# A change to a kernel

A Trainium2 kernel in Tile. Each change is traced through the code before it is run; then its result is given, and at the end why.

## The inputs

From the reference program:

~~~python
D_MODEL = 2048
BATCH = 1
SEQ = 256
DEPTH = 1
N_MIXERS = 3
D_FF = 4 * D_MODEL
D_PLE = 256
NORM_EPS = 1e-6
LN_EPS = 1e-5
NEG = -1e30
NSA_HEADS = 16
NSA_KV_HEADS = 4
NSA_HPG = NSA_HEADS // NSA_KV_HEADS
NSA_HEAD_DIM = D_MODEL // NSA_HEADS
NSA_CMP_LEN = 32
NSA_CMP_STRIDE = 16
NSA_CMP_HIDDEN = NSA_HEAD_DIM
NSA_SEL_LEN = 64
NSA_SEL_TOPK = 16
NSA_SEL_LOCAL = 2
NSA_WINDOW = 512
NSA_Q_BLOCK = 32
NSA_FORCE = 1e9
NSA_IN_WIDTH = NSA_HEADS * NSA_HEAD_DIM + 6 * NSA_KV_HEADS * NSA_HEAD_DIM + 3 * NSA_HEADS
CONV_WIDTH = 31
CONV_INNER = D_MODEL
GLA_HEADS = 4
GLA_DK = D_MODEL // 2 // GLA_HEADS
GLA_DV = D_MODEL // GLA_HEADS
GLA_GATE_RANK = 16
GLA_GATE_NORM = 16.0
GLA_CHUNK = 64
GLA_IN_WIDTH = 2 * GLA_HEADS * GLA_DK + 2 * GLA_HEADS * GLA_DV + GLA_GATE_RANK
N_MIXERS_2 = 4
HEAD_DIM = 64
N_HEADS = D_MODEL // HEAD_DIM
N_KV_HEADS = N_HEADS // 4
GQA_GROUP = N_HEADS // N_KV_HEADS
WINDOW = 128
Q_BLOCK = 128
DIFF_HEADS = D_MODEL // (2 * HEAD_DIM)
def setup_inputs(seed=0):
    out = dict(first_inputs(seed))
    for name, value in second_inputs(seed + 1).items():
        if name != "x":
            out[name + "_2"] = value
    return out
def setup_inputs(seed=0):
    import zlib
    import numpy as np
    out = dict(_drawn_inputs(seed))
    spreads = {}
    factors = {'norm_mix': 6.166,
     'norm_ffn': 9.225,
     'norm_ple': 200.0,
     'nsa_cmp_pos_k': 22.749,
     'nsa_cmp_pos_v': 35.265,
     'swa_sinks_2': 3.333,
     'p': 8.0,
     'ple_w_proj': 8.0,
     'ple_w_gate': 8.0}
    for name, (base, spread) in spreads.items():
        noise = np.random.default_rng([zlib.crc32(name.encode()), seed]).standard_normal(out[name].shape)
        drawn = base * np.exp(spread * noise) if base else spread * noise
        out[name] = __import__('jax').numpy.asarray(drawn.astype(out[name].dtype))
    for name, factor in factors.items():
        out[name] = (out[name] * factor).astype(out[name].dtype)
    return out
~~~

## The kernel

This version passes the check below. Parts that the changes do not touch are left out, as marked.

~~~python
import math
import numpy as np
import concourse.bass as bass
from concourse import mybir
F32 = mybir.dt.float32
F32R = mybir.dt.float32r
AF = mybir.ActivationFunctionType
ALU = mybir.AluOpType
P = 128
S = 256
D = 2048
KD = D // P
NEG = -1e30
EPS = 1e-6
G = 4
CMP_L = 32
CMP_STRIDE = 16
N_CMP = 15
NSA_SCALE = 128 ** -0.5
SWA_HEADS = 32
SWA_SCALE = 0.125
BUCKETS = 32
BAND = 383
BANDP = 384
# ... lines 25 to 30 stand in the diff
W_SPLIT = 4
V_MIX, V_FFN, V_PLE, V_FIN = 0, 16, 32, 48
V_G2 = 64
V_CONV = 128
V_POSK = V_CONV + 3 * 88
V_POSV = V_POSK + CMP_L
# ... lines 37 to 39 left out
NV = V_W2V + P
# ... lines 41 to 43 left out
C_CVALID = 544
NC_ = 576
# ... lines 46 to 54 stand in the diff
        j, i = divmod(t, 4)
        for h in (8 * j + i, 8 * j + 4 + i):
            cols.extend(range(64 * h, 64 * h + 64))
    return np.asarray(cols)
def _conv_tiles(q):
    return [(i, NFF2 + i) for i in range(q * QUART, (q + 1) * QUART)]
# ... lines 61 to 104 stand in the diff
    pad = -n % 16
    flat = np.concatenate(out + [np.zeros((pad, P, P), np.float32)])
    return np.ascontiguousarray(flat.reshape(-1, 16, P, P).transpose(0, 2, 1, 3)).reshape(-1, P, 16 * P)
def _cols(v):
    return v.reshape(-1, P).T
def _vectors(a):
    out = np.empty((P, NV), np.float32)
    for at, name in ((V_MIX, "norm_mix"), (V_FFN, "norm_ffn"), (V_PLE, "norm_ple")):
        out[:, at : at + 16] = _cols(a[name][0])
    out[:, V_FIN : V_FIN + 16] = _cols(a["norm_final"])
    out[:, V_G2 : V_G2 + 64] = _cols(a["norm_g_2"][0])
    out[:, V_CONV : V_CONV + 264] = _cols(a["ffn_conv_2"][0])
    out[:, V_POSK : V_POSK + CMP_L] = a["nsa_cmp_pos_k"][0].T
    out[:, V_POSV : V_POSV + CMP_L] = a["nsa_cmp_pos_v"][0].T
    heads = [h for t in range(16) for h in (8 * (t // 4) + t % 4,) * 2 + (8 * (t // 4) + 4 + t % 4,) * 2]
    out[:, V_SINK : V_SINK + 64] = a["swa_sinks_2"][0][heads][None, :]
# ... lines 121 to 126 stand in the diff
    c[:, C_ONE : C_ONE + P] = 1.0
    i = np.arange(P)
    c[:, C_MASK + P : C_MASK + 2 * P] = np.where(i[None, :] <= i[:, None], 0.0, NEG)
    end = np.arange(16) * CMP_STRIDE + CMP_L - 1
    for qb in range(2):
        ok = (end[None, :] <= (i + qb * P)[:, None]) & (np.arange(16) < N_CMP)[None, :]
# ... lines 133 to 141 left out
    band = np.zeros((BUCKETS, 2 * BANDP), np.float32)
    band[bucket, np.arange(BANDP)] = 1.0 / SWA_SCALE
    band[:, BANDP:] = np.where(seen, 0.0, NEG)[None, :]
    return c, band
class Weights:
    def __init__(self, nc, pool, src):
        self.nc, self.pool, self.src = nc, pool, src
        self.n = src.shape[0]
        self.at = self.n_dma = self.n_split = 0
        self.raw, self.hi, self.lo = {}, {}, {}
    def load(self, upto, engine=None):
        while self.n_dma < min(upto, self.n):
            c = self.n_dma
            t = self.pool.tile([P, 16 * P], F32, tag="w_raw", name=f"w_raw{c}", bufs=W_RAW)
            half = UNIT * P
# ... lines 157 to 163 left out
    def split(self, upto):
        nc = self.nc
        while self.n_split < min(upto, 2 * self.n):
            u = self.n_split
            self.load(u // 2 + 1)
# ... lines 169 to 176 stand in the diff
                self.raw.pop(u // 2)
                self.load(u // 2 + 1 + W_RAW)
    def take(self, n=1):
        u, o = divmod(self.at, UNIT)
        assert o + n <= UNIT
        if o == 0:
            self.split(u + 1 + LOOK)
            self.hi.pop(u - 1, None)
            self.lo.pop(u - 1, None)
        self.at += n
        s = slice(o * P, (o + n) * P)
        return self.hi[u][:, s], self.lo[u][:, s]
class Program:
    def __init__(self, tc, ins, out):
        self.tc, self.nc, self.ins, self.out = tc, tc.nc, ins, out
        self.uid = 0
    def tile(self, pool, shape, dtype, tag, bufs=1):
        self.uid += 1
        return pool.tile(shape, dtype, tag=tag, name=f"{tag}_{self.uid}", bufs=bufs)
    def tmp(self, tag, bufs=2, shape=(P, S), dtype=F32):
        return self.tile(self.base, list(shape), dtype, tag, bufs)
    def ps_mm(self):
        return self.tile(self.psum, [P, 512], F32, "mm", 2)
    def ps_att(self):
        return self.tile(self.psum, [P, 512], F32, "att", 6)
    def slot(self, i, dtype):
        pool = self.base if i < 16 else self.pool_y if i < 24 else self.pool_z
        return self.tile(pool, [P, 512], dtype, f"slot{i}")
    def vec(self, col):
        return self.vecs[:, col : col + 1]
    def mm(self, ps, xs):
        nc, n = self.nc, len(xs)
        for i, x in enumerate(xs):
# ... lines 210 to 224 stand in the diff
        nc.scalar.activation(t, ps[:, S : 2 * S], AF.Copy)
        z = self.tmp("z", 4) if out is None else out
        nc.vector.tensor_tensor(z, ps[:, :S], t, op=ALU.add)
        return z
    def split(self, hi, lo, src, gain=None):
        nc = self.nc
        if gain is None:
            nc.scalar.activation(hi, src, AF.Copy)
            nc.vector.tensor_tensor(lo, src, hi.bitcast(F32), op=ALU.subtract)
        else:
            nc.scalar.activation(hi, src, AF.Copy, scale=gain)
            nc.vector.scalar_tensor_tensor(lo, src, gain, hi.bitcast(F32), op0=ALU.mult, op1=ALU.subtract)
    def split512(self, dst, src, gain=None):
        self.split(dst[:, :S], dst[:, S : 2 * S], src, gain)
    def add_square(self, acc, src, first):
        nc = self.nc
        if first:
            nc.gpsimd.tensor_tensor(acc, src, src, op=ALU.mult)
        else:
# ... lines 244 to 262 stand in the diff
        nc.vector.reciprocal(r, y)
        a = self.tmp("rs_a", 2, (P, 2))
        nc.vector.tensor_tensor(a, r, r, op=ALU.mult)
        nc.vector.tensor_tensor(a, a, ve, op=ALU.mult)
        nc.vector.tensor_scalar(a, a, -0.5, 1.5, op0=ALU.mult, op1=ALU.add)
# ... lines 268 to 279 stand in the diff
        return out
    def build(self):
        tc, nc, ins = self.tc, self.nc, self.ins
        self.base = tc.alloc_tile_pool(name="base", bufs=1)
        self.psum = tc.alloc_tile_pool(name="psum", bufs=1, space=bass.MemoryType.PSUM)
        self.dram = tc.alloc_tile_pool(name="dram", bufs=1, space=bass.MemoryType.DRAM)
        self.w = Weights(nc, self.base, ins["w"])
        self.vecs = self.tile(self.base, [P, NV], F32, "vecs")
        cst = self.tile(self.base, [P, NC_], F32, "cst")
        self.ident = cst[:, C_ID : C_ID + P]
        self.ones = cst[:, C_ONE : C_ONE + P]
# ... lines 291 to 297 stand in the diff
        self.w.load(1)
        for i in range(1, 8):
            nc.sync.dma_start(x0[i], ins["x"][:, 2 * i : 2 * i + 2])
# ... lines 301 to 306 stand in the diff
        for k in range(KD):
            src = x0[k // 2][:, k % 2]
            if k % 4 == 0 and k < 12:
                self.w.split(k // 4 + 1)
            x = self.slot(k, F32R)
            self.split512(x, src, self.vec(V_MIX + k))
# ... lines 313 to 320 left out
        for pool in (self.pool_z, self.pool_y, self.dram, self.psum, self.base):
            pool.release()
# ... lines 323 to 348 stand in the diff
            vlo[name] = self.tile(pool, [P, 2, 512], F32R, f"vlo_{name}")
            ps_v[name] = [self.ps_att(), self.ps_att()]
            self.mm_rows(ps_v[name], xs)
# ... lines 352 to 358 stand in the diff
        ps = self.ps_att()
        hi, lo = self.w.take(8)
        hi, lo = (a[:, : 48 * KD].rearrange("p (k c) -> p k c", k=KD) for a in (hi, lo))
        for b in range(2):
            o_ps = ps[:, 48 * b : 48 * (b + 1)]
            for k in range(KD):
                xh, xl = xs[k][:, b * P : (b + 1) * P], xs[k][:, S + b * P : S + (b + 1) * P]
# ... lines 366 to 369 left out
        for b in range(2):
            nc.scalar.activation(gates[:, b].rearrange("p h c -> p (h c)"), ps[:, 48 * b : 48 * (b + 1)],
                                 AF.Sigmoid, scale=rc[:, b : b + 1])
        def project(out):
            ps = self.ps_mm()
            self.mm(ps, xs)
            z = self.total(ps)
            if out is None:
# ... lines 378 to 409 stand in the diff
            ps0, ps1 = self.ps_att(), [self.ps_att(), self.ps_att()]
            for h in range(2):
                q = qs[2 * i + h]
# ... lines 413 to 496 left out
        def values(i):
# ... lines 498 to 516 left out
            both = ps.rearrange("p (h t) -> p h t", h=2)
# ... lines 518 to 520 left out
        def after():
            nonlocal step
            for f, i in todo.pop(step, []):
                f(i)
# ... lines 525 to 595 stand in the diff
        nc.vector.tensor_tensor(z, ps[:, :60], t, op=ALU.add)
        h = self.tile(pool, [P, 60], F32, f"ch_{name}")
        nc.scalar.activation(h, z, AF.Silu)
        ps = self.ps_att()
        if name == "k":
            nc.tensor.matmul(ps[:, :60], lhsT=self.vecs[:, V_W2K : V_W2K + P], rhs=h, start=True, stop=True)
            src = ps[:, :60].rearrange("p (g n) -> p g n", g=G)
            self.split(kc[:, 0, :, :N_CMP], kc[:, 1, :, :N_CMP], src)
        else:
            for g in range(G):
                nc.tensor.matmul(ps[:N_CMP, g * P : (g + 1) * P], lhsT=h[:, g * N_CMP : (g + 1) * N_CMP],
# ... lines 607 to 646 stand in the diff
        self.pool_z = tc.alloc_tile_pool(name="slots_z", bufs=1)
# ... lines 648 to 687 stand in the diff
        rb = None
        for j in range(4):
# ... lines 690 to 704 stand in the diff
        vh = self.tile(pool, [P, 2, 4, 192], F32R, "vh")
        vl = self.tile(pool, [P, 2, 4, 192], F32R, "vl")
        for t in (vh, vl):
            nc.gpsimd.memset(t[:, :, :, 64:128].bitcast(F32), 0.0)
        ps_v = [self.ps_att(), self.ps_att()]
        self.mm_rows(ps_v, xs)
        for b in range(2):
            src = ps_v[b].rearrange("p (j a d) -> p j a d", j=4, a=2)
# ... lines 713 to 715 left out
        o, qs, sm, pt = {}, {}, {}, {}
# ... lines 717 to 768 left out
        def values(t):
# ... lines 770 to 772 left out
            first = True
            for b in range(2):
                for h in range(2):
                    dst = ps[:, b * P : S]
                    n = S - b * P
                    c = slice(h * n, (h + 1) * n)
                    ph, pl = (h0, l0) if b == 0 else (h1, l1)
                    v_h, v_l = (v[:, b, j, 64 * h : 64 * h + P] for v in (vh, vl))
                    nc.tensor.matmul(dst, lhsT=v_h, rhs=ph[:, c], start=first, stop=False)
# ... lines 782 to 788 stand in the diff
        def after():
            nonlocal step
            for f, i in todo.pop(step, []):
                f(i)
            step += 1
        for t in range(16):
            ps = self.ps_mm()
            self.mm(ps, xs)
            z = self.total(ps)
# ... lines 798 to 849 stand in the diff
            nc.vector.scalar_tensor_tensor(c, u[:, 1 : S + 1], w[1], c, op0=ALU.mult, op1=ALU.add)
            nc.vector.scalar_tensor_tensor(c, u[:, :S], w[0], c, op0=ALU.mult, op1=ALU.add)
            return c
        def hidden(i, ps_g, ps_v):
            cg, cv = conv(ps_g, i), conv(ps_v, NFF2 + i)
            sg = self.tmp("sg", 2)
            nc.scalar.activation(sg, cg, AF.Silu)
            h = self.tmp("hz", 2)
            nc.vector.tensor_tensor(h, sg, cv, op=ALU.mult)
            hs[i] = self.tile(pool, [P, 512], F32R, "h", QUART + 3)
            self.split512(hs[i], h)
        def up(pairs):
            for g, _ in pairs:
                ps = [self.ps_mm(), self.ps_mm()]
# ... lines 864 to 917 stand in the diff
    import concourse.tile as tile
    from concourse.bass_utils import run_bass_kernel_spmd
    a = {k: np.asarray(v) for k, v in inputs.items()}
# ... lines 921 to 926 stand in the diff
        "band": band,
        "table": np.ascontiguousarray(a["rel_bias_table_2"]),
# ... lines 929 to 931 left out
    ins = {
# ... lines 933 to 942 stand in the diff
~~~

## The check

Each version is built for the chip and then run in the instruction-level simulator with its race detector on. The run must end, and the outputs must be finite and agree with the reference within bounds. A version can fail by a data race, a semaphore race, a deadlock, NaN or inf, wrong values, a read of memory that it has not written, or a refusal by the build. The simulator fills memory that was never written with NaN and refuses most reads of bytes that still belong to an earlier tile. Tile gives a tile its slot at its first write; tiles of one tag take their slots in the order in which the code first writes them, while other ready work may be reordered; a deadlock over slots is found when the kernel is built.

## Change 1, to the kernel above

~~~diff
--- before.py
+++ after.py
@@ -25,6 +25,8 @@
 NFF1 = 64
 NFF2 = 44
 QUART = NFF2 // 4
+COLS = 512
+NG = D // COLS
 UNIT = 8
 LOOK = 2
 W_RAW = 3
@@ -46,9 +48,9 @@
 def _m_major(w):
     k, m = w.shape
     return w.reshape(k // P, P, m // P, P).transpose(2, 0, 1, 3).reshape(-1, P, P)
-def _k_major(w):
+def _g_major(w):
     k, m = w.shape
-    return w.reshape(k // P, P, m // P, P).transpose(0, 2, 1, 3).reshape(-1, P, P)
+    return w.reshape(k // P, P, m // COLS, COLS // P, P).transpose(2, 0, 3, 1, 4).reshape(-1, P, P)
 def _swa_order():
     cols = []
     for t in range(16):
@@ -61,44 +63,45 @@
 def _stream(a):
     w = a["nsa_w_in"][0]
     kv = {n: w[:, 2048 + 512 * i : 2560 + 512 * i] for i, n in enumerate(("kc", "vc", "ks", "vs", "kw", "vw"))}
-    out = [_k_major(kv["vs"]), _k_major(kv["vw"])]
+    out = [_g_major(kv["vs"]), _g_major(kv["vw"])]
     gates = w[:, 5120:5168].reshape(KD, P, 48).transpose(1, 0, 2).reshape(P, 6, P)
     out += [gates.transpose(1, 0, 2), np.zeros((2, P, P), np.float32)]
-    out += [_m_major(kv["kc"]), _m_major(kv["vc"])]
-    for g in range(G):
-        out.append(_m_major(kv["ks"][:, g * P : (g + 1) * P]))
-        out.append(_m_major(kv["kw"][:, g * P : (g + 1) * P]))
-        if g == 0:
-            out.append(a["nsa_cmp_w1_k"][0].reshape(CMP_L, P, P))
-            out.append(a["nsa_cmp_w1_v"][0].reshape(CMP_L, P, P))
-        out.append(_m_major(w[:, g * 512 : (g + 1) * 512]))
-    w = a["nsa_w_out"][0]
-    out += [_m_major(w[:1536]), _m_major(w[1536:])]
+    tiles = [_m_major(kv[n]).reshape(G, KD, P, P) for n in ("kc", "vc", "ks", "kw")]
+    q = _m_major(w[:, :2048]).reshape(4 * G, KD, P, P)
+    w1k, w1v = (a[f"nsa_cmp_w1_{n}"][0].reshape(4, CMP_L // 4, P, P) for n in "kv")
+    out += list(tiles[0])
+    for c in range(4):
+        out += [tiles[1][c], w1k[c]]
+    for c, t in enumerate((tiles[2][0], tiles[3][0], q[0], q[1])):
+        out += [t, w1v[c]]
+    out += list(q[2:4])
+    for g in range(1, G):
+        out += [tiles[2][g], tiles[3][g], *q[4 * g : 4 * g + 4]]
+    out.append(_g_major(a["nsa_w_out"][0]))
     for h in range(2):
         out.append(_m_major(a["ffn_w1"][0][:, h * 4096 : (h + 1) * 4096]))
-        out.append(_m_major(a["ffn_w2"][0][h * 4096 : (h + 1) * 4096]))
-    gate = _m_major(a["ple_w_gate"][0]).reshape(KD, KD, P, P)
-    proj = _m_major(a["ple_w_proj"][0]).reshape(KD, 2, P, P)
+        out.append(_g_major(a["ffn_w2"][0][h * 4096 : (h + 1) * 4096]))
+    gate = _g_major(a["ple_w_gate"][0]).reshape(NG, -1, P, P)
+    proj = _g_major(a["ple_w_proj"][0]).reshape(NG, -1, P, P)
     out.append(np.concatenate([gate, proj], axis=1).reshape(-1, P, P))
     w = a["swa_w_in_2"][0]
     order = _swa_order()
     out.append(_m_major(w[:, 2048:2560]))
-    out.append(_k_major(w[:, 2560:3072]))
+    out.append(_g_major(w[:, 2560:3072]))
     out.append(_m_major(w[:, :2048][:, order]))
-    w = a["swa_w_out_2"][0][order]
-    out += [_m_major(w[:1536]), _m_major(w[1536:])]
+    out.append(_g_major(a["swa_w_out_2"][0][order]))
     up = a["ffn_w_up_2"][0].reshape(KD, P, 2 * NFF2, P)
     down = a["ffn_w_down_2"][0]
     def ups(pairs):
         return up[:, :, [m for pair in pairs for m in pair]]
     first = _conv_tiles(0)
-    out.append(ups(first[:4]).transpose(0, 2, 1, 3).reshape(-1, P, P))
-    out.append(ups(first[4:]).transpose(2, 0, 1, 3).reshape(-1, P, P))
+    out.append(ups(first[:2]).transpose(0, 2, 1, 3).reshape(-1, P, P))
+    out.append(ups(first[2:]).transpose(2, 0, 1, 3).reshape(-1, P, P))
     for q in range(4):
         nxt = _conv_tiles(q + 1) if q < 3 else []
         if nxt:
             out.append(ups(nxt[:1]).transpose(2, 0, 1, 3).reshape(-1, P, P))
-        out.append(_m_major(down[q * QUART * P : (q + 1) * QUART * P]))
+        out.append(_g_major(down[q * QUART * P : (q + 1) * QUART * P]))
         if nxt:
             out.append(ups(nxt[1:]).transpose(2, 0, 1, 3).reshape(-1, P, P))
     n = sum(len(b) for b in out)
@@ -121,6 +124,8 @@
     out[:, V_W2K : V_W2K + P] = a["nsa_cmp_w2_k"][0]
     out[:, V_W2V : V_W2V + P] = a["nsa_cmp_w2_v"][0]
     return out
+def _rows(a):
+    return np.stack([a["norm_final"], a["norm_g_2"][0, 1], a["norm_g_2"][0, 3]])
 def _constants():
     c = np.zeros((P, NC_), np.float32)
     c[:, C_ID : C_ID + P] = np.eye(P)
@@ -169,8 +174,10 @@
             raw = self.raw[u // 2][:, (u % 2) * UNIT * P : (u % 2 + 1) * UNIT * P]
             hi = self.pool.tile([P, UNIT * P], F32R, tag="w_hi", name=f"w_hi{u}", bufs=W_SPLIT)
             lo = self.pool.tile([P, UNIT * P], F32R, tag="w_lo", name=f"w_lo{u}", bufs=W_SPLIT)
-            nc.scalar.activation(hi, raw, AF.Copy)
-            nc.vector.tensor_tensor(lo, raw, hi.bitcast(F32), op=ALU.subtract)
+            half = UNIT * P // 2
+            for c in (slice(0, half), slice(half, 2 * half)) if u == 0 else (slice(0, 2 * half),):
+                nc.scalar.activation(hi[:, c], raw[:, c], AF.Copy)
+                nc.vector.tensor_tensor(lo[:, c], raw[:, c], hi[:, c].bitcast(F32), op=ALU.subtract)
             self.hi[u], self.lo[u] = hi, lo
             self.n_split += 1
             if u % 2:
@@ -210,15 +217,15 @@
             hi, lo = self.w.take()
             nc.tensor.matmul(ps, lhsT=hi, rhs=x, start=i == 0, stop=False)
             nc.tensor.matmul(ps[:, S:], lhsT=lo, rhs=x[:, :S], start=False, stop=i == n - 1)
-    def mm_rows(self, ps, xs):
+    def mm_rows(self, ps, xs, first=True, last=True):
         nc, n = self.nc, len(xs)
         for i, x in enumerate(xs):
             hi, lo = self.w.take(4)
             for b in range(2):
                 xh, xl = x[:, b * P : (b + 1) * P], x[:, S + b * P : S + (b + 1) * P]
-                nc.tensor.matmul(ps[b], lhsT=xh, rhs=hi, start=i == 0, stop=False)
+                nc.tensor.matmul(ps[b], lhsT=xh, rhs=hi, start=first and i == 0, stop=False)
                 nc.tensor.matmul(ps[b], lhsT=xh, rhs=lo, start=False, stop=False)
-                nc.tensor.matmul(ps[b], lhsT=xl, rhs=hi, start=False, stop=i == n - 1)
+                nc.tensor.matmul(ps[b], lhsT=xl, rhs=hi, start=False, stop=last and i == n - 1)
     def total(self, ps, out=None):
         nc = self.nc
         t = self.tmp("t", 3)
@@ -244,19 +251,26 @@
             sq = self.tmp("sq", 2)
             nc.gpsimd.tensor_tensor(sq, src, src, op=ALU.mult)
             nc.gpsimd.tensor_tensor(acc, acc, sq, op=ALU.add)
-    def mean_square(self, acc, ps=None):
+    def mean_square(self, acc):
         nc = self.nc
-        ps = self.ps_att() if ps is None else ps
+        ps = self.ps_att()
         for b in range(2):
             nc.tensor.matmul(ps[:, 2 * b : 2 * b + 2], lhsT=acc[:, b * P : (b + 1) * P],
                              rhs=self.ones[:, :2], start=True, stop=True)
         v = self.tmp("ms", 4, (P, 2))
-        nc.vector.tensor_scalar(v, ps[:, 0:4:2], 1.0 / D, None, op0=ALU.mult)
+        nc.vector.tensor_scalar(v, ps[:, 0:4:2], 1.0 / D, EPS, op0=ALU.mult, op1=ALU.add)
         return v
-    def rsqrt(self, v):
+    def row_squares(self, acc, src):
+        junk = self.tile(self.base, [P, COLS], F32, "junk")
+        self.nc.scalar.activation(junk, src, AF.Square, accum_out=acc)
+    def row_mean(self, acc, eps=EPS):
         nc = self.nc
-        ve = self.tmp("rs_v", 2, (P, 2))
-        nc.vector.tensor_scalar(ve, v, EPS, None, op0=ALU.add)
+        v = self.tmp("ms", 4, (P, 2))
+        nc.vector.tensor_reduce(v, acc, axis=mybir.AxisListType.X, op=ALU.add)
+        nc.vector.tensor_scalar(v, v, 1.0 / D, eps, op0=ALU.mult, op1=ALU.add)
+        return v
+    def rsqrt(self, ve):
+        nc = self.nc
         y = self.tmp("rs_y", 2, (P, 2))
         nc.scalar.activation(y, ve, AF.Sqrt)
         r = self.tmp("rs_r", 2, (P, 2))
@@ -268,12 +282,27 @@
         out = self.tmp("rs_o", 4, (P, 2))
         nc.vector.tensor_tensor(out, r, a, op=ALU.mult)
         return out
-    def spread(self, col, tag, ps=None):
+    def columns(self, rows, g, at, gain):
+        nc = self.nc
+        out = []
+        for k0 in (0, 2):
+            ps = self.ps_mm()
+            for kk in range(2):
+                for b in range(2):
+                    c = kk * S + b * P
+                    nc.tensor.transpose(ps[:, c : c + P], rows[b][:, (k0 + kk) * P : (k0 + kk + 1) * P], self.ident)
+            for kk in range(2):
+                k = 4 * g + k0 + kk
+                x = self.slot(at + k, F32R)
+                self.split512(x, ps[:, kk * S : (kk + 1) * S], self.vec(gain + k))
+                out.append(x)
+        return out
+    def spread(self, col, tag):
         nc = self.nc
         diag = self.tmp("diag", 1, (P, 2, P))
         for b in range(2):
             nc.vector.tensor_scalar(diag[:, b], self.ident, col[:, b : b + 1], None, op0=ALU.mult)
-        ps = self.ps_att() if ps is None else ps
+        ps = self.ps_att()
         nc.tensor.matmul(ps[:, :S], lhsT=self.ones, rhs=diag.rearrange("p b t -> p (b t)"), start=True, stop=True)
         out = self.tmp(tag, 1)
         nc.scalar.activation(out, ps[:, :S], AF.Copy)
@@ -291,7 +320,7 @@
         self.mask = cst[:, C_MASK : C_MASK + S]
         self.cmask = cst[:, C_CMASK : C_CMASK + 32].rearrange("p (b n) -> p b n", b=2)
         self.cvalid = cst[:, C_CVALID : C_CVALID + 32].rearrange("p (b n) -> p b n", b=2)
-        nc.scalar.dma_start(self.vecs, ins["vec"])
+        nc.scalar.dma_start(self.vecs[:, :KD], ins["vec"][:, :KD])
         left_x = tc.alloc_tile_pool(name="x0", bufs=1)
         x0 = [self.tile(left_x, [P, 2, S], F32, f"x{i}") for i in range(8)]
         nc.sync.dma_start(x0[0], ins["x"][:, 0:2])
@@ -301,6 +330,7 @@
             if i % 3 == 0:
                 self.w.load(1 + i // 3)
         nc.scalar.dma_start(cst, ins["cst"])
+        nc.scalar.dma_start(self.vecs[:, KD:], ins["vec"][:, KD:])
         self.w.load(W_RAW)
         xs = []
         acc = self.tmp("acc", 2)
@@ -323,26 +353,22 @@
         assert (self.w.at + 15) // 16 == self.w.n, (self.w.at, self.w.n)
     def band_bias(self):
         nc, ins = self.nc, self.ins
-        pool = self.tc.alloc_tile_pool(name="band", bufs=1, side="right")
+        pool = self.tc.alloc_tile_pool(name="band", bufs=1)
         table = self.tile(pool, [BUCKETS, SWA_HEADS], F32, "table")
         hot = self.tile(pool, [BUCKETS, 2 * BANDP], F32, "hot")
-        nc.scalar.dma_start(table, ins["table"])
-        nc.scalar.dma_start(hot, ins["band"])
-        self.late_band = (pool, table, hot)
-    def band_bias_end(self):
-        nc = self.nc
-        pool, table, hot = self.late_band
+        nc.sync.dma_start(table, ins["table"])
+        nc.sync.dma_start(hot, ins["band"])
         ps = self.ps_att()
         nc.tensor.matmul(ps[:SWA_HEADS, :BANDP], lhsT=table, rhs=hot[:, :BANDP], start=True, stop=True)
         rows = self.tile(pool, [SWA_HEADS, BANDP], F32, "rows")
         nc.vector.tensor_tensor(rows, ps[:SWA_HEADS, :BANDP], hot[:, BANDP:], op=ALU.add)
         self.band = self.tile(self.dram, [SWA_HEADS, P, BANDP], F32, "bandd")
-        nc.scalar.dma_start(self.band, rows[:, None, :].to_broadcast([SWA_HEADS, P, BANDP]))
+        for h in range(0, SWA_HEADS, 8):
+            nc.sync.dma_start(self.band[h : h + 8], rows[h : h + 8, None, :].to_broadcast([8, P, BANDP]))
         pool.release()
     def nsa(self, xs, acc):
         tc, nc = self.tc, self.nc
         kv_pool = pool = tc.alloc_tile_pool(name="nsa", bufs=1)
-        self.band_bias()
         vhi, vlo, ps_v = {}, {}, {}
         for name in ("s", "w"):
             vhi[name] = self.tile(pool, [P, 2, 512], F32R, f"vhi_{name}")
@@ -352,7 +378,6 @@
             if name == "s":
                 rc = self.rsqrt(self.mean_square(acc))
                 rb = self.spread(rc, "rb")
-                self.band_bias_end()
         for name in ("s", "w"):
             for b in range(2):
                 self.split(vhi[name][:, b], vlo[name][:, b], ps_v[name][b], rc[:, b : b + 1])
@@ -378,32 +403,40 @@
                 out = self.tmp("pz", 2)
             nc.gpsimd.tensor_tensor(out, z, rb, op=ALU.mult)
             return out
+        kh, kl, qs = {}, {}, {}
+        def key(g, r):
+            if r == 0:
+                kh[g] = self.tile(kv_pool, [P, 2, 2, P], F32R, "kh", 2)
+                kl[g] = self.tile(kv_pool, [P, 2, 2, P], F32R, "kl", 2)
+            z = project(None).rearrange("p (b t) -> p b t", b=2)
+            self.split(kh[g][:, :, r], kl[g][:, :, r], z)
+        def query(h):
+            qs[h] = self.tile(kv_pool, [P, 512], F32R, "q", 4)
+            self.split512(qs[h], project(None))
         cpool = tc.alloc_tile_pool(name="cmp", bufs=1, side="right")
-        raw = {}
-        for name in ("k", "v"):
-            raw[name] = self.tile(cpool, [P, G, S], F32, f"raw_{name}")
-            for g in range(G):
-                project(raw[name][:, g])
-        kh, kl = {}, {}
-        def keys(g):
-            kh[g] = self.tile(kv_pool, [P, 2, 2, P], F32R, "kh", 2)
-            kl[g] = self.tile(kv_pool, [P, 2, 2, P], F32R, "kl", 2)
-            for r in range(2):
-                z = project(None).rearrange("p (b t) -> p b t", b=2)
-                self.split(kh[g][:, :, r], kl[g][:, :, r], z)
-        keys(0)
         kc = self.tile(pool, [P, 2, G, 16], F32R, "kc")
         vc = self.tile(pool, [16, 2, G, P], F32R, "vc")
         nc.vector.memset(kc.bitcast(F32), 0.0)
         nc.vector.memset(vc.bitcast(F32), 0.0)
-        for name, pos in (("k", V_POSK), ("v", V_POSV)):
-            self.compress(cpool, name, raw[name], pos, kc, vc)
+        raw = {}
+        for name in ("k", "v"):
+            raw[name] = self.tile(cpool, [P, G, S], F32, f"raw_{name}")
+        for g in range(G):
+            project(raw["k"][:, g])
+        ck = self.compress(cpool, "k", raw["k"], V_POSK, kc, vc)
+        for g in range(G):
+            project(raw["v"][:, g])
+            next(ck)
+        cv = self.compress(cpool, "v", raw["v"], V_POSV, kc, vc)
+        for f, i in ((lambda r: key(0, r), 0), (lambda r: key(0, r), 1), (query, 0), (query, 1)):
+            f(i)
+            next(cv)
         cpool.release()
         o_pool = tc.alloc_tile_pool(name="nsa_o", bufs=1, side="right")
         o = [self.tile(o_pool, [P, 2, 512], F32R, f"o{i}") for i in range(8)]
         pool = tc.alloc_tile_pool(name="att", bufs=1)
         pc = self.tile(pool, [P, 2, 2, 16], F32, "pc")
-        qs, sm, pt = {}, {}, {}
+        sm, pt = {}, {}
         def scores(i):
             g = i // 2
             k_h, k_l = kh[g].rearrange("p b r t -> p (b r t)"), kl[g].rearrange("p b r t -> p (b r t)")
@@ -525,71 +558,64 @@
             step += 1
         for g in range(G):
             if g:
-                keys(g)
-                after()
-                after()
+                for r in range(2):
+                    key(g, r)
+                    after()
             for h in range(4 * g, 4 * g + 4):
-                qs[h] = self.tile(pool, [P, 512], F32R, "q", 4)
-                self.split512(qs[h], project(None))
+                if h > 1:
+                    query(h)
                 if h % 2:
                     todo.setdefault(step + 1, []).append((scores, h // 2))
                     todo.setdefault(step + 3, []).insert(0, (flip, h // 2))
                     todo.setdefault(step + 4, []).append((values, h // 2))
                 after()
-        def o_rows(h):
-            return o[h // 2][:, h % 2]
-        hres = self.hres = []
-        for m in range(KD):
-            if m % 2 == 0:
-                pair = self.slot(m // 2, F32)
-                hres += [pair[:, :S], pair[:, S:]]
-            ps = self.ps_mm()
-            self.mm(ps, [o_rows(h) for h in range(12)])
-            self.total(ps, hres[m])
+        heads = [o[h // 2][:, h % 2] for h in range(16)]
+        ps = [self.ps_mm(), self.ps_mm()]
+        for h in range(0, 12, 3):
+            self.mm_rows(ps, heads[h : h + 3], h == 0, False)
             after()
         assert not todo
         pool.release()
         kv_pool.release()
         self.pool_y = tc.alloc_tile_pool(name="slots_y", bufs=1)
-        x_pool = tc.alloc_tile_pool(name="xin", bufs=1, side="right")
-        xin = self.tile(x_pool, [P, KD, S], F32, "xin")
-        nc.sync.dma_start(xin, self.ins["x"])
-        self.acc = self.tmp("acc", 2)
+        self.hres = [[self.slot(16 + NG * b + g, F32) for g in range(NG)] for b in range(2)]
+        for g in range(NG):
+            for b in range(2):
+                nc.sync.dma_start(self.hres[b][g], self.ins["xn"][:, b, g * COLS : (g + 1) * COLS])
+        self.acc = self.tmp("racc", 2, (P, 2, NG))
         self.xs = []
-        for m in range(KD):
-            ps = self.ps_mm()
-            self.mm(ps, [o_rows(h) for h in range(12, 16)])
-            nc.gpsimd.tensor_tensor(hres[m], hres[m], xin[:, m], op=ALU.add)
-            z = self.total(ps)
-            nc.vector.tensor_tensor(hres[m], hres[m], z, op=ALU.add)
-            x = self.slot(8 + m, F32R)
-            self.split512(x, hres[m], self.vec(V_FFN + m))
-            self.add_square(self.acc, hres[m], m == 0)
-            self.xs.append(x)
-        x_pool.release()
+        for g in range(NG):
+            if g == 0:
+                self.mm_rows(ps, heads[12:], False, True)
+            else:
+                ps = [self.ps_att(), self.ps_att()]
+                self.mm_rows(ps, heads)
+            for b in range(2):
+                h = self.hres[b][g]
+                nc.vector.tensor_tensor(h, ps[b], h, op=ALU.add)
+                self.row_squares(self.acc[:, b, g : g + 1], h)
+            self.xs += self.columns([self.hres[b][g] for b in range(2)], g, 0, V_FFN)
         o_pool.release()
     def compress(self, pool, name, raw, pos, kc, vc):
         nc = self.nc
-        blk = self.tile(pool, [P, CMP_L, G, N_CMP], F32, "blk")
+        ps = self.ps_att()
         for c in range(4):
-            ls = slice(8 * c, 8 * c + 8)
+            blk = self.tile(pool, [P, 8, G, N_CMP], F32, "blk", 2)
             for g in range(G):
                 src = bass.AP(tensor=raw.tensor, offset=raw[:, g, 8 * c : 8 * c + 1].offset,
                               ap=[list(raw.ap[0]), [1, 8], [CMP_STRIDE, N_CMP]])
                 nc.gpsimd.tensor_tensor(
-                    blk[:, ls, g], src,
+                    blk[:, :, g], src,
                     self.vecs[:, pos + 8 * c : pos + 8 * c + 8, None].to_broadcast([P, 8, N_CMP]), op=ALU.add)
-        both = self.tile(pool, [P, CMP_L, 2, 60], F32R, "blkr")
-        flat = blk.rearrange("p l g n -> p l (g n)")
-        for c in range(2):
-            ls = slice(16 * c, 16 * c + 16)
-            self.split(both[:, ls, 0], both[:, ls, 1], flat[:, ls])
-        ps = self.ps_att()
-        for l in range(CMP_L):
-            hi, lo = self.w.take()
-            nc.tensor.matmul(ps[:, :120], lhsT=hi, rhs=both[:, l].rearrange("p a n -> p (a n)"),
-                             start=l == 0, stop=False)
-            nc.tensor.matmul(ps[:, 60:120], lhsT=lo, rhs=both[:, l, 0], start=False, stop=l == CMP_L - 1)
+            both = self.tile(pool, [P, 8, 2, 60], F32R, "blkr", 2)
+            self.split(both[:, :, 0], both[:, :, 1], blk.rearrange("p l g n -> p l (g n)"))
+            for l in range(8):
+                hi, lo = self.w.take()
+                nc.tensor.matmul(ps[:, :120], lhsT=hi, rhs=both[:, l].rearrange("p a n -> p (a n)"),
+                                 start=c + l == 0, stop=False)
+                nc.tensor.matmul(ps[:, 60:120], lhsT=lo, rhs=both[:, l, 0], start=False, stop=c == 3 and l == 7)
+            if c < 3:
+                yield
         t = self.tile(pool, [P, 60], F32, "cz")
         nc.scalar.activation(t, ps[:, 60:120], AF.Copy)
         z = self.tile(pool, [P, 60], F32, "cs")
@@ -607,40 +633,38 @@
                                  rhs=self.vecs[:, V_W2V : V_W2V + P], start=True, stop=True)
             src = ps[:N_CMP].rearrange("p (g d) -> p g d", g=G)
             self.split(vc[:N_CMP, 0], vc[:N_CMP, 1], src)
+        yield
     def ffn(self):
         tc, nc, xs, hres = self.tc, self.nc, self.xs, self.hres
         pool = tc.alloc_tile_pool(name="ffn", bufs=1)
-        acc, self.acc = self.acc, self.tmp("acc", 2)
+        r2 = self.tmp("r2", 1, (P, 2))
+        nc.vector.reciprocal(r2, self.row_mean(self.acc))
+        self.acc = self.tmp("racc", 2, (P, 2, NG))
+        self.xs = []
         half = NFF1 // 2
         for part in range(2):
             hs = []
             for m in range(half):
                 ps = self.ps_mm()
                 self.mm(ps, xs)
-                if part == 0 and m == 1:
-                    rc = self.rsqrt(self.mean_square(acc))
-                    rc2 = self.tmp("rc2", 1, (P, 2))
-                    nc.vector.tensor_tensor(rc2, rc, rc, op=ALU.mult)
-                    rb2 = self.spread(rc2, "rb")
                 z = self.total(ps)
                 h = self.tmp("hz", 2)
                 nc.vector.scalar_tensor_tensor(h, z, 0.0, z, op0=ALU.max, op1=ALU.mult)
                 hr = self.tile(pool, [P, 512], F32R, f"h{m}")
                 self.split512(hr, h)
                 hs.append(hr)
-            if part == 1:
-                self.xs = []
-            for m in range(KD):
-                ps = self.ps_mm()
-                self.mm(ps, hs)
-                z = self.total(ps)
-                nc.vector.tensor_tensor(z, z, rb2, op=ALU.mult)
-                nc.vector.tensor_tensor(hres[m], hres[m], z, op=ALU.add)
+            if part == 0:
+                self.band_bias()
+            for g in range(NG):
+                ps = [self.ps_att(), self.ps_att()]
+                self.mm_rows(ps, hs)
+                for b in range(2):
+                    h = hres[b][g]
+                    nc.vector.scalar_tensor_tensor(h, ps[b], r2[:, b : b + 1], h, op0=ALU.mult, op1=ALU.add)
+                    if part == 1:
+                        self.row_squares(self.acc[:, b, g : g + 1], h)
                 if part == 1:
-                    x = self.slot(8 + m, F32R)
-                    self.split512(x, hres[m], self.vec(V_PLE + m))
-                    self.add_square(self.acc, hres[m], m == 0)
-                    self.xs.append(x)
+                    self.xs += self.columns([hres[b][g] for b in range(2)], g, 0, V_PLE)
         pool.release()
     def ple(self):
         tc, nc, xs, hres = self.tc, self.nc, self.xs, self.hres
@@ -648,40 +672,34 @@
         pool = tc.alloc_tile_pool(name="ple", bufs=1)
         pin = self.tile(pool, [P, 2, S], F32, "pin")
         nc.sync.dma_start(pin, self.ins["p"])
+        gain = self.tile(pool, [P, D], F32, "gain")
+        nc.sync.dma_start(gain, self.ins["rows"][0:1].to_broadcast([P, D]))
         pr = [self.tile(pool, [P, 512], F32R, f"pr{k}") for k in range(2)]
         for k in range(2):
             self.split512(pr[k], pin[:, k])
-        acc = self.acc
-        self.acc = self.tmp("acc", 2)
-        self.acc2 = self.tmp("acc2", 1)
+        r = self.rsqrt(self.row_mean(self.acc))
+        self.acc = self.tmp("racc", 2, (P, 2, NG))
+        self.acc2 = self.tmp("racc2", 1, (P, 2, NG))
         self.xs = []
-        rb = None
-        for m in range(KD):
-            ps = self.ps_mm()
-            self.mm(ps, xs)
-            psp = self.ps_att()
-            self.mm(psp, pr)
-            if rb is None:
-                rb = self.spread(self.rsqrt(self.mean_square(acc)), "rb")
-            z = self.total(ps)
-            nc.vector.tensor_tensor(z, z, rb, op=ALU.mult)
-            sg = self.tmp("sg", 2)
-            nc.scalar.activation(sg, z, AF.Sigmoid)
-            e = self.total(psp)
-            nc.vector.tensor_tensor(e, e, sg, op=ALU.mult)
-            h = self.tmp("hz", 2)
-            nc.vector.tensor_tensor(h, hres[m], e, op=ALU.add)
-            nc.scalar.activation(hres[m], h, AF.Copy, scale=self.vec(V_FIN + m))
-            x = self.slot(24 + m, F32R)
-            self.split512(x, hres[m], self.vec(V_G2 + m))
-            self.add_square(self.acc, h, m == 0)
-            self.add_square(self.acc2, hres[m], m == 0)
-            self.xs.append(x)
+        for g in range(NG):
+            ps = [self.ps_att(), self.ps_att()]
+            self.mm_rows(ps, xs)
+            psp = [self.ps_att(), self.ps_att()]
+            self.mm_rows(psp, pr)
+            for b in range(2):
+                h = hres[b][g]
+                sg = self.tile(pool, [P, COLS], F32, "sg", 2)
+                nc.scalar.activation(sg, ps[b], AF.Sigmoid, scale=r[:, b : b + 1])
+                nc.vector.tensor_tensor(sg, psp[b], sg, op=ALU.mult)
+                nc.vector.tensor_tensor(h, h, sg, op=ALU.add)
+                self.row_squares(self.acc[:, b, g : g + 1], h)
+                nc.vector.tensor_tensor(h, h, gain[:, g * COLS : (g + 1) * COLS], op=ALU.mult)
+                self.row_squares(self.acc2[:, b, g : g + 1], h)
+            self.xs += self.columns([hres[b][g] for b in range(2)], g, 24, V_G2)
         pool.release()
     def swa(self):
         tc, nc, xs, hres = self.tc, self.nc, self.xs, self.hres
         pool = tc.alloc_tile_pool(name="swa", bufs=1)
-        acc, acc2 = self.acc, self.acc2
         nsink = self.tile(pool, [P, 64], F32, "nsink")
         nc.scalar.activation(nsink, self.vecs[:, V_SINK : V_SINK + 64], AF.Copy, scale=-1.0)
         kt = [self.tile(pool, [P, 512], F32R, f"kt{j}") for j in range(4)]
@@ -690,15 +708,15 @@
             ps = self.ps_mm()
             self.mm(ps, xs)
             if rb is None:
-                r4 = self.rsqrt(self.mean_square(acc))
-                v5 = self.mean_square(acc2)
+                r4 = self.rsqrt(self.row_mean(self.acc))
+                v5 = self.row_mean(self.acc2, 0.0)
                 nc.vector.tensor_tensor(v5, v5, r4, op=ALU.mult)
                 nc.vector.tensor_tensor(v5, v5, r4, op=ALU.mult)
+                nc.vector.tensor_scalar(v5, v5, EPS, None, op0=ALU.add)
                 s5 = self.rsqrt(v5)
                 rc = self.tmp("rc2", 1, (P, 2))
                 nc.vector.tensor_tensor(rc, r4, s5, op=ALU.mult)
                 rb = self.spread(rc, "rb")
-                r4b = self.spread(r4, "r4b")
             z = self.total(ps)
             nc.vector.tensor_tensor(z, z, rb, op=ALU.mult)
             self.split512(kt[j], z)
@@ -782,7 +800,7 @@
                     nc.tensor.matmul(dst, lhsT=v_h, rhs=pl[:, c], start=False, stop=False)
                     nc.tensor.matmul(dst, lhsT=v_l, rhs=ph[:, c], start=False, stop=b == 1 and h == 1)
                     first = False
-            o[t] = self.slot(8 + t, F32R)
+            o[t] = self.slot(t, F32R)
             self.split512(o[t], ps[:, :S])
         todo = {}
         step = 0
@@ -798,52 +816,61 @@
             nc.vector.tensor_tensor(z, z, rb, op=ALU.mult)
             qs[t] = self.tile(pool, [P, 512], F32R, "q", 3)
             self.split512(qs[t], z)
-            nc.gpsimd.tensor_tensor(hres[t], hres[t], r4b, op=ALU.mult)
+            if t % 2 == 0:
+                h = hres[t // 8][t // 2 % NG]
+                nc.gpsimd.tensor_scalar(h, h, r4[:, t // 8 : t // 8 + 1], 1.0, op0=ALU.mult, op1=ALU.mult)
             todo.setdefault(t + 1, []).append((scores, t))
             todo.setdefault(t + 2, []).insert(0, (flip, t))
             todo.setdefault(t + 3, []).insert(0, (values, t))
             after()
-        ms = []
-        for m in range(KD):
-            if m % 2 == 0:
-                pair = self.slot(24 + m // 2, F32)
-                ms += [pair[:, :S], pair[:, S:]]
-            ps = self.ps_mm()
-            self.mm(ps, [o[t] for t in range(12)])
-            self.total(ps, ms[m])
+        heads = [o[t] for t in range(12)]
+        ps = [self.ps_mm(), self.ps_mm()]
+        for t in range(0, 12, 3):
+            self.mm_rows(ps, heads[t : t + 3], t == 0, False)
             after()
         assert not todo
-        acc = self.tmp("acc", 2)
-        for m in range(KD):
-            ps = self.ps_mm()
-            self.mm(ps, [o[t] for t in range(12, 16)])
-            z = self.total(ps)
-            nc.vector.tensor_tensor(z, z, ms[m], op=ALU.add)
-            self.add_square(acc, z, m == 0)
-            nc.scalar.activation(ms[m], z, AF.Copy, scale=self.vec(V_G2 + 16 + m))
+        heads = [o[t] for t in range(16)]
         pool.release()
-        r6 = self.spread(self.rsqrt(self.mean_square(acc)), "rb")
-        self.acc = self.tmp("acc", 2)
+        gain = []
+        for g in range(NG):
+            gain.append(self.slot(32 + g, F32))
+            nc.sync.dma_start(gain[g], self.ins["rows"][1:2, g * COLS : (g + 1) * COLS].to_broadcast([P, COLS]))
+        acc = self.tmp("racc", 2, (P, 2, NG))
+        ms = [[self.slot(24 + NG * b + g, F32) for g in range(NG)] for b in range(2)]
+        for g in range(NG):
+            if g == 0:
+                self.mm_rows(ps, heads[12:], False, True)
+            else:
+                ps = [self.ps_att(), self.ps_att()]
+                self.mm_rows(ps, heads)
+            for b in range(2):
+                self.row_squares(acc[:, b, g : g + 1], ps[b])
+                nc.vector.tensor_tensor(ms[b][g], ps[b], gain[g], op=ALU.mult)
+        r6 = self.rsqrt(self.row_mean(acc))
+        self.acc = self.tmp("racc", 2, (P, 2, NG))
         self.xs = []
-        for m in range(KD):
-            t = self.tmp("z", 4)
-            nc.vector.tensor_tensor(t, ms[m], r6, op=ALU.mult)
-            nc.vector.tensor_tensor(hres[m], hres[m], t, op=ALU.add)
-            x = self.slot(8 + m, F32R)
-            self.split512(x, hres[m], self.vec(V_G2 + 32 + m))
-            self.add_square(self.acc, hres[m], m == 0)
-            self.xs.append(x)
+        for g in range(NG):
+            for b in range(2):
+                h = hres[b][g]
+                nc.vector.scalar_tensor_tensor(h, ms[b][g], r6[:, b : b + 1], h, op0=ALU.mult, op1=ALU.add)
+            self.xs += self.columns([hres[b][g] for b in range(2)], g, 0, V_G2 + 32)
+            for b in range(2):
+                self.row_squares(self.acc[:, b, g : g + 1], hres[b][g])
     def conv_ffn(self):
         tc, nc, xs, hres = self.tc, self.nc, self.xs, self.hres
         pool = tc.alloc_tile_pool(name="conv", bufs=1)
         hs = {}
-        self.rb = None
-        acc = self.acc
+        gain = self.tile(pool, [P, D], F32, "gain")
+        nc.sync.dma_start(gain, self.ins["rows"][2:3].to_broadcast([P, D]))
+        us = [self.tile(pool, [P, S + 2], F32, f"u{i}") for i in range(4)]
+        for u in us:
+            nc.gpsimd.memset(u[:, :2], 0.0)
+        count = 0
         def conv(ps, f):
-            z = self.total(ps)
-            u = self.tile(pool, [P, S + 2], F32, "u", 3)
-            nc.gpsimd.memset(u[:, :2], 0.0)
-            nc.gpsimd.tensor_tensor(u[:, 2:], z, self.rb, op=ALU.mult)
+            nonlocal count
+            u = us[count % len(us)]
+            count += 1
+            nc.gpsimd.tensor_tensor(u[:, 2:], self.total(ps), rb, op=ALU.mult)
             c = self.tile(pool, [P, S], F32, "c", 4)
             w = [self.vec(V_CONV + 88 * j + f) for j in range(3)]
             nc.scalar.activation(c, u[:, 2:], AF.Copy, scale=w[2])
@@ -864,54 +891,47 @@
                 for s in ps:
                     self.mm(s, xs)
                 hidden(g, *ps)
-        ys = []
+        ys = [[self.slot(32 + NG * b + g, F32) for g in range(NG)] for b in range(2)]
+        acc = self.tmp("racc", 2, (P, 2, NG))
         def down(q):
-            for m in range(KD):
-                if q == 0 and m % 2 == 0:
-                    pair = self.slot(24 + m // 2, F32)
-                    ys.extend([pair[:, :S], pair[:, S:]])
-                ps = self.ps_att()
-                self.mm(ps, [hs[i] for i, _ in _conv_tiles(q)])
-                if q == 0:
-                    self.total(ps, ys[m])
-                    continue
-                z = self.total(ps)
-                nc.vector.tensor_tensor(ys[m], ys[m], z, op=ALU.add)
-                if q == 3:
-                    self.add_square(self.acc, ys[m], m == 0)
-                    nc.scalar.activation(ys[m], ys[m], AF.Copy, scale=self.vec(V_G2 + 48 + m))
+            for g in range(NG):
+                ps = [self.ps_att(), self.ps_att()]
+                self.mm_rows(ps, [hs[i] for i, _ in _conv_tiles(q)])
+                for b in range(2):
+                    y = ys[b][g]
+                    if q == 0:
+                        nc.scalar.activation(y, ps[b], AF.Copy)
+                        continue
+                    nc.vector.tensor_tensor(y, ps[b], y, op=ALU.add)
+                    if q == 3:
+                        self.row_squares(acc[:, b, g : g + 1], y)
+                        nc.vector.tensor_tensor(y, y, gain[:, g * COLS : (g + 1) * COLS], op=ALU.mult)
         first = _conv_tiles(0)
-        ps8 = [self.ps_mm() for _ in range(2)] + [self.ps_att() for _ in range(6)]
+        ps4 = [self.ps_mm(), self.ps_mm(), self.ps_att(), self.ps_att()]
         for k in range(KD):
-            for ps in ps8:
+            for ps in ps4:
                 hi, lo = self.w.take()
                 nc.tensor.matmul(ps, lhsT=hi, rhs=xs[k], start=k == 0, stop=False)
                 nc.tensor.matmul(ps[:, S:], lhsT=lo, rhs=xs[k][:, :S], start=False, stop=k == KD - 1)
-        col = None
-        hold = [self.tile(pool, [P, S], F32, "hold", 2) for _ in range(2)]
-        for ps, z in zip(ps8[:2], hold):
-            self.total(ps, z)
-        self.rb = self.spread(self.rsqrt(self.mean_square(acc, self.ps_mm())), "rb", self.ps_mm())
-        self.acc = self.tmp("acc", 2)
-        total = self.total
-        self.total = lambda z, out=None: z
-        hidden(first[0][0], *hold)
-        self.total = total
-        for n, (i, _) in enumerate(first[1:4]):
-            hidden(i, ps8[2 * n + 2], ps8[2 * n + 3])
-        up(first[4:])
+        rb = self.spread(self.rsqrt(self.row_mean(self.acc)), "rb")
+        for n, (i, _) in enumerate(first[:2]):
+            hidden(i, ps4[2 * n], ps4[2 * n + 1])
+        up(first[2:])
         for q in range(4):
             nxt = _conv_tiles(q + 1) if q < 3 else []
             up(nxt[:1])
             down(q)
             up(nxt[1:])
-        r7 = self.spread(self.rsqrt(self.mean_square(self.acc)), "rb")
-        for m in range(0, KD, 2):
-            for k in (m, m + 1):
-                eng = nc.vector if k % 4 else nc.gpsimd
-                eng.tensor_tensor(ys[k], ys[k], r7, op=ALU.mult)
-                eng.tensor_tensor(ys[k], ys[k], hres[k], op=ALU.add)
-                nc.sync.dma_start(self.out[:, k], ys[k])
+        r7 = self.rsqrt(self.row_mean(acc))
+        for g in range(NG):
+            for b in range(2):
+                y = ys[b][g]
+                if g == 1:
+                    nc.scalar.activation(y, y, AF.Copy, scale=r7[:, b : b + 1])
+                    nc.gpsimd.tensor_tensor(y, y, hres[b][g], op=ALU.add)
+                else:
+                    nc.vector.scalar_tensor_tensor(y, y, r7[:, b : b + 1], hres[b][g], op0=ALU.mult, op1=ALU.add)
+                nc.sync.dma_start(self.out[:, b, g * COLS : (g + 1) * COLS], y)
         pool.release()
 def kernel(**inputs):
     import concourse.bacc as bacc
@@ -921,6 +941,8 @@
     cst, band = _constants()
     arrays = {
         "x": np.ascontiguousarray(a["x"][0].T.reshape(KD, P, S).transpose(1, 0, 2)),
+        "xn": np.ascontiguousarray(a["x"][0].reshape(2, P, D).transpose(1, 0, 2)),
+        "rows": _rows(a),
         "p": np.ascontiguousarray(a["p"][0, 0].T.reshape(2, P, S).transpose(1, 0, 2)),
         "vec": _vectors(a),
         "cst": cst,
@@ -933,10 +955,10 @@
         k: nc.dram_tensor(f"in_{k}", v.shape, mybir.dt.from_np(v.dtype), kind="ExternalInput").ap()
         for k, v in arrays.items()
     }
-    out = nc.dram_tensor("out_0", (P, KD, S), F32, kind="ExternalOutput").ap()
+    out = nc.dram_tensor("out_0", (P, 2, D), F32, kind="ExternalOutput").ap()
     with tile.TileContext(nc) as tc:
         if True:
             Program(tc, ins, out).build()
     r = run_bass_kernel_spmd(nc, [{f"in_{k}": v for k, v in arrays.items()}], core_ids=[0])
     got = r.results[0]["out_0"]
-    return np.ascontiguousarray(got.transpose(1, 0, 2).reshape(D, S).T).reshape(1, S, D)
+    return np.ascontiguousarray(got.transpose(1, 0, 2)).reshape(1, S, D)
~~~

### Trace

1. The hunks in order.
   - Constants: `COLS = 512`, `NG = 4`.
   - Host packing: `_g_major` replaces `_k_major`, `_stream` is reordered, `_rows` is added.
   - `Weights.split` cuts unit 0 into halves.
   - `mm_rows` gains `first`/`last`.
   - EPS moves from `rsqrt` into `mean_square` and `row_mean`. New: `row_squares` (tags `junk`, `racc`) and `columns` (two `mm` banks per group).
   - `vecs` is loaded in two DMAs. `band_bias` moves into `ffn`.
   - NSA: `q` moves to `kv_pool`, `compress` becomes a generator, and the output projection works by rows.
   - `ffn`, `ple`, `swa`, `conv_ffn`: `hres` lives by rows in slots 16-23, with new slot numbers elsewhere.
   - Output shape becomes (P, 2, D).

2. Weight layout. `transpose(2, 0, 3, 1, 4)` orders tiles as group, k, column tile. `take(4)` therefore yields 512 contiguous columns for one k, which is what `mm_rows` multiplies. For m = 512 this equals the old `_k_major`.

3. Stream order in NSA. K projections use `tiles[0]`, four times 16 tiles. Then `project(raw["v"][:, g]); next(ck)` consumes `tiles[1][c], w1k[c]`, 16 + 8. Then key 0/0, key 0/1, query 0 and query 1 each alternate with eight tiles of `w1v`, as written by the `zip`-like loop. `q[2:4]` serve h = 2, 3 because `if h > 1` skips 0 and 1. Groups 1-3 take ks, kw and four q. All match.

4. Unit crossing: can `assert o + n <= UNIT` fire? NSA out takes 3 x 4 = 12 tiles per chunk, so offsets are 0 or 4. `ple` takes 64 + 8 per group, matching `concatenate([gate, proj], axis=1)` at 72. `down` takes 44 per group and 176 per quarter, a multiple of 8, so the next `take()` starts aligned. `ps4` takes 16 x 4 tiles, in the k-then-m order of `ups(first[:2]).transpose(0, 2, 1, 3)`. It does not fire.

5. Generator. Yields follow c = 0, 1, 2; the fourth `next` runs c = 3, the finish, and the last `yield`. Four calls are made for k and for v, so no StopIteration occurs and `kc`, `vc` are written before `cpool.release()`. `start=c + l == 0` holds once only. Its `att` bank stays open while `project` uses `mm` banks, so no other `first_mm` clears its bits. The largest element read is 24 + 7 + 16 x 14 = 255, inside S.

6. NSA schedule. Steps: h 0-3 at 0-3, two key steps before each later group, h = 15 at step 21. `scores(7)` falls at 22, `flip(7)` at 24, `values(7)` at 25. The tail loop `range(0, 12, 3)` gives steps 22, 23, 24, 25, exactly enough for `assert not todo`. Heads 0-11 need `values(5)`: h = 11 registers at step 15, so it runs at 19, before the first `mm_rows`. Heads 12-15 are read only after step 25.

7. SWA schedule. `values(15)` falls at step 18; the tail gives 16-19. The list of `o[0..11]` is built after `values(12)` at step 15. The full list is built after the tail, so every key exists.

8. Can the held `mm` banks deadlock? `ps = [self.ps_mm(), self.ps_mm()]` holds both slots across `after()`. `scores` in NSA uses `ps_att`. The PSUM allocations of `flip`, of both `values`, and of the SWA `scores` are left out. If one used `mm` while both were held, the later heads could never arrive. No printed line shows that, so the point stays open as a risk. After the accumulation, `columns` asks for `mm` only once the vector adds have read the two banks.

9. Ring depths. `q` has four buffers: query 4 at step 6 replaces q0, read by `scores(0)` at step 2. `kh` has two: key 2 at step 10 replaces kh[0], read by `scores(1)` at step 4. Both readers precede their replacement in the code.

10. Slots. NSA `columns` writes 0-15 after the last query read the first `xs`. FFN part 1 rewrites 0-15 after its own up projections; the local `xs` keeps the old list. `ple` writes 24-39. SWA `o` takes 0-15, whose PLE readers are past; `gain` takes 32-35 after all q projections of `xs`; `ms` takes 24-31. In `swa`, `columns` at 0 follows the last `mm_rows(ps, heads)`. `ys` takes 32-39 after `gain` was read. No tile is wanted while a later-emitted reader still needs its predecessor.

11. Row state. `racc` has two buffers and at most two live tiles: in `conv_ffn`, `acc` is first written at q == 3, when the one read for `r6` is done. Each of the eight columns is written by `accum_out` before `row_mean`. The Trainium skill says the accumulator adds fp32 results along the free dim; that the output starts fresh is not printed here, so a small doubt remains.

12. Operand legality. `scalar_tensor_tensor(h, ps[b], r2[:, b : b + 1], h, ...)` has one PSUM tensor input, within the Trainium skill's limit of one for VectorE. `row_squares(..., ps[b])` reads PSUM on ScalarE beside a VectorE read of the same bank; Tile serializes such a same-bank pair of two engines within one tile. GpSimd only sees `hres`, `total`, `rb`, `u`, `y`, all SBUF. `columns` transposes fp32 into fp32 PSUM, four aligned 128-column pieces that accumulate nothing.

13. Arithmetic. FFN: relu squared of an unscaled input times `1/(mean + eps)` is the old `rc * rc`. SWA: `row_mean(self.acc2, 0.0)`, times r4 twice, plus EPS, equals the old sum with EPS inside `rsqrt`. `h = hres[t // 8][t // 2 % NG]` for even t visits all eight tiles once. Gains: rows 0, 1, 2 are norm_final, g2[1], g2[3], matching the former V_FIN, V_G2+16, V_G2+48. The output transpose gives token b*128+p.

14. Conv padding. `us` holds four fixed tiles whose first two columns are zeroed once; `conv` writes only `u[:, 2:]`. Reuse after four calls waits on its readers through Tile. `rb` is assigned before the first `hidden` call. `h` has 14 buffers: 11 + 1 are live before `down(q)`, and the fifteenth write follows `down(0)` in the code.

15. `band_bias`. The pool opens above `ffn` and is released before it. Four DMAs of eight heads cover all 32, before SWA reads the DRAM tile.

16. Space in `conv_ffn`, in bytes.
   - Base: slots 32768, `w_raw` 24576, `w_hi`/`w_lo` 32768, `vecs` about 3104, `cst` 2304.
   - Base temporaries: `acc` 2048, `sq` 2048, `t` 3072, `z` 4096, `diag` 1024, `rb` 1024, `hz` 2048, `pz` 2048, `sg` 2048, `junk` 2048, small ones in the printed lines about 608. Base is about 117632.
   - `pool_y` 16384, `pool_z` 32768: 166784.
   - Conv pool: `gain` 8192, `us` 4 x 1056 = 4224, `c` 4096, `h` 28672: 45184.
   - Total 211968 against about 212992 (208 KiB). It fits by roughly 1 KiB, provided the left-out lines put nothing more in `base`.
   FFN with the band is 134016 + 65536 + 4736 = 204288, which fits.

17. Weighing. No printed line yields a wrong value, an unordered access or a stale slot. The riskiest new access is the rewrite of slots 0-15 by `columns`, closed by its place after the last `self.mm(ps, xs)` or, in `swa`, the last `mm_rows(ps, heads)`. What remains is the conv space margin of about 1 KiB (a refusal by the build) and then the held `mm` banks. The forecast is a pass, with the space margin as the leading way to fail.

Verdict before the run: it passes the check (chance of passing: 73 in 100).

### Result

The version passed the check.

## Why change 1 passed

A near version deadlocked:

~~~text
DeadlockException: Deadlock detected!
Tile slot16_1185_12378 (needed by I-12379, InstActivation from kernel.py::239) is waiting for a slot of tag 'slot16' of pool 'slots_y' (bufs=1); all of that tag's slots are held by slot16_447_3627.
Tile slot17_1205_12499 (needed by I-12500, InstActivation from kernel.py::239) is waiting for a slot of tag 'slot17' of pool 'slots_y' (bufs=1); all of that tag's slots are held by slot17_448_3628.
Tile slot18_1225_12619 (needed by I-12620, InstActivation from kernel.py::239) is waiting for a slot of tag 'slot18' of pool 'slots_y' (bufs=1); all of that tag's slots are held by slot18_449_3629.
[cut]
~~~

From that version to this one:

~~~diff
--- before.py
+++ after.py
@@ -801,5 +801,5 @@
                     nc.tensor.matmul(dst, lhsT=v_l, rhs=ph[:, c], start=False, stop=b == 1 and h == 1)
                     first = False
-            o[t] = self.slot(8 + t, F32R)
+            o[t] = self.slot(t, F32R)
             self.split512(o[t], ps[:, :S])
         todo = {}
~~~

The easiest place to break was the storage of the SWA heads. The change moves the residual rows into `self.hres = [[self.slot(16 + NG * b + g, F32) ...` , which are slots 16 to 23, and they stay live to the end: `conv_ffn` still adds `hres[b][g]`. Each slot tag has one buffer. `o[t] = self.slot(t, F32R)` puts the sixteen heads in 0 to 15, where the earlier `xs` tiles are no longer read.

The near version kept `self.slot(8 + t, F32R)`, so t = 8 to 15 asked for slots 16 to 23. Its message says `slot16_1185_12378` waits for tag 'slot16' of pool 'slots_y', held by `slot16_447_3627`, with 17 and 18 alike. The holders' numbers 447, 448 and 449 are consecutive, as the `hres` list makes its tiles, and besides the waiting `o[t]` only that list asks for slots 16 to 18. Counted from the diff's hunk headers, line 239 is the first Copy in `split`.

The wait closes a cycle. `o[8]` needs slot 16; slot 16 is freed only after later readers of `hres[0][0]`, such as the `r6` update; `r6` needs `mm_rows(ps, heads)`, which reads `o[8]`.

The rule comes from the message and the stated slot behaviour: a tile waits until the tag's holder is released. In the kernel before the change, `8 + t` was safe because `hres` sat in pairs in slots 0 to 7.

On a chip. No chip run of this version is shown, and a pass in the simulator leaves that open.

The trace in hindsight. The forecast was right. Step 10 decided it: it places `o` in 0-15 with its old readers past. It never says that `hres` occupies 16-23 for the rest of the kernel, and step 17 names `columns` on 0-15 as the riskiest access, so the real hazard was closed only in part.

One false statement, in step 12: "GpSimd only sees `hres`, `total`, `rb`, `u`, `y`". GpSimd also takes `blk`, `raw` and `vecs` in `compress`, and `r4` in `swa`; all are in SBUF, so its conclusion stands. The schedule counts recompute, and so does the space sum of 211968 over the printed lines.

The pass settles the doubts over held `mm` banks, space and accumulator start for the build and simulator. Steps 8, 11 and 16 rested partly on left-out lines or unprinted behaviour.

To carry over. When a change moves long-lived tiles to other single-buffer slot numbers, list every later `slot(...)` range written while they live, including loops the move does not otherwise touch, and check that the ranges are disjoint.
